# A change to a kernel

A Trainium2 kernel in raw Bass. Each change is traced through the code before it is run; then its result is given, and at the end why.

## The inputs

From the reference program:

~~~python
D_MODEL = 1024
BATCH = 1
SEQ = 256
DEPTH = 1
PLE_DIM = 256
EPS = 1e-6
ROPE_THETA = 10000.0
MOBA_HEADS = 8
MOBA_HEAD_DIM = 64
MOBA_BLOCK = 256
MOBA_TOPK = 3
MOBA_Q_CHUNK = 16
MOBA_WIDTH = MOBA_HEADS * MOBA_HEAD_DIM
MLA_HEADS = 8
MLA_Q_LORA = 256
MLA_KV_LORA = 128
MLA_NOPE_DIM = 64
MLA_ROPE_DIM = 32
MLA_V_DIM = 64
MLA_QK_DIM = MLA_NOPE_DIM + MLA_ROPE_DIM
MLA_WIDTH = MLA_HEADS * MLA_V_DIM
MLA_Q_BLOCK = 128
N_EXPERTS = 32
TOP_K = 4
D_EXPERT = 1024
SWIGLU_LIMIT = 7.0
SWIGLU_ALPHA = 1.702
EXPERT_ROW_BLOCK = 128
IN_SPLITS = (MOBA_WIDTH, MOBA_WIDTH, MOBA_WIDTH, MLA_Q_LORA, MLA_KV_LORA, MLA_ROPE_DIM, D_MODEL, D_MODEL)
D_IN = 3 * MOBA_WIDTH + MLA_Q_LORA + MLA_KV_LORA + MLA_ROPE_DIM + 2 * D_MODEL
DEPTH_2 = 2
CONV_WIDTH = D_MODEL // 2
CONV_HEADS = 8
CONV_K = 3
POOL_WIDTH = D_MODEL // 2
POOL_WINDOWS = (2, 4, 8, 16)
POOL_GROUPS = len(POOL_WINDOWS)
POOL_GROUP_DIM = POOL_WIDTH // POOL_GROUPS
MIX_WIDTH = CONV_WIDTH + POOL_WIDTH
def setup_inputs(seed=0):
    out = dict(first_inputs(seed))
    for name, value in second_inputs(seed + 1).items():
        if name != "x":
            out[name + "_2"] = value
    return out
def setup_inputs(seed=0):
    import zlib
    import numpy as np
    out = dict(_drawn_inputs(seed))
    spreads = {}
    factors = {'moba_q_norm': 3.107,
     'moba_k_norm': 3.696,
     'mla_q_lat_norm': 6.933,
     'mla_kv_lat_norm': 4.156,
     'mla_q_norm': 2.918,
     'mla_k_norm': 4.051,
     'b_gate_up': 7.992,
     'b_down': 8.0,
     'g_ple': 39.664,
     'b_ada_2': 3.136,
     'g_post_2': 4.135}
    for name, (base, spread) in spreads.items():
        noise = np.random.default_rng([zlib.crc32(name.encode()), seed]).standard_normal(out[name].shape)
        drawn = base * np.exp(spread * noise) if base else spread * noise
        out[name] = __import__('jax').numpy.asarray(drawn.astype(out[name].dtype))
    for name, factor in factors.items():
        out[name] = (out[name] * factor).astype(out[name].dtype)
    return out
~~~

## The kernel

This version passes the check below. Parts that the changes do not touch are left out, as marked.

~~~python
import numpy as np
import concourse.bass as bass
from concourse import mybir
from contextlib import ExitStack
P = 128
S, D = 256, 1024
HALVES = S // P
KC = D // P
HEADS, HD = 8, 64
QL, KVL, ROPE, QK = 256, 128, 32, 96
NOPE, VD = 64, 64
E, TOPK, F = 32, 4, 1024
CAP = 64
ROUNDS = S // CAP
PCOLS = ROUNDS * E
EPS = 1e-6
LIMIT, ALPHA = 7.0, 1.702
THETA = 10000.0
LAYERS = 2
NORMS = 8
NEG = -1e30
POOL_WINDOWS = (2, 4, 8, 16)
PAD = 16
SLOTS = 12
SLOT = 2048
C_ID, C_BEFORE, C_ONES, C_SLOT = 0, P, 2 * P, 3 * P
C_CAUSAL = 4 * P
C_MCOS = C_CAUSAL + 3 * P
C_MSIN = C_MCOS + HALVES * HD
C_LCOS = C_MSIN + HALVES * HD
C_LSIN = C_LCOS + HALVES * ROPE
C_SEL = C_LSIN + HALVES * ROPE
C_THR = C_SEL + PCOLS
C_MHALF = C_THR + ROUNDS
NCONST = C_MHALF + 1
A_MIX, A_LAT, A_FFN, A_PLE = 0, 8, 11, 19
A_PRE, A_POST, A_CONV, A_PSC = 27, 43, 59, 83
NA = 91
B_ADA, B_C = 0, 48
NB = 56
def shape_constants():
# ... lines 42 to 45 left out
    c[:, C_SLOT:C_SLOT + P] = np.tile(np.arange(CAP), 2)
# ... lines 47 to 49 left out
    def rope(dim):
        half = dim // 2
        inv = np.float32(THETA) ** (-(np.arange(half, dtype=np.float32) / np.float32(half)))
        ang = np.arange(S, dtype=np.float32)[:, None] * inv[None, :].astype(np.float32)
        cos, sin = np.cos(ang), np.sin(ang)
        put = lambda a: a.reshape(HALVES, P, dim).transpose(1, 0, 2).reshape(P, HALVES * dim)
        return put(np.concatenate([cos, cos], 1)), put(np.concatenate([-sin, sin], 1))
# ... lines 57 to 64 left out
def build(nc, t, out):
    fp32, i32, u32 = mybir.dt.float32, mybir.dt.int32, mybir.dt.uint32
    ALU = mybir.AluOpType
    ACT = mybir.ActivationFunctionType
    AX = mybir.AxisListType.X
    V, G, A, T = nc.vector, nc.gpsimd, nc.scalar, nc.tensor
    ds = bass.ds
    ctx = ExitStack()
    with ctx:
        def sb(name, shape, dt=fp32):
            return ctx.enter_context(nc.sbuf_tensor(name, shape, dt))
        def sem(name):
            return ctx.enter_context(nc.semaphore(name))
        ring = sb("ring", [P, SLOTS, SLOT])
        X = sb("X", [P, HALVES, D])
        HN = sb("HN", [P, HALVES, D])
        HT = sb("HT", [P, KC, S])
# ... lines 82 to 87 left out
        mods = sb("mods", [P, LAYERS, 24])
# ... lines 89 to 94 left out
        ps = ctx.enter_context(nc.psum_tensor("ps", [P, 8, 512], fp32))
        def view(kb, n, pattern=None, **kw):
            a = arena[:, kb * 256:kb * 256 + n]
            return a.rearrange(pattern, **kw) if pattern else a
        ident = const[:, C_ID:C_ID + P]
        before = const[:, C_BEFORE:C_BEFORE + P]
# ... lines 101 to 120 left out
        SQ = view(56, HALVES * 768)
        vec_rows = view(56, 2 * P, "p (a b) -> p a b", a=2)
        SW = view(62, 1024)
# ... lines 124 to 135 left out
        pickw = view(28, HALVES * P, "p (a b) -> p a b", a=HALVES)
        esel = view(29, CAP)
        wo2 = view(0, KC * D, "p (a b) -> p a b", a=KC)
        W3 = PAD + S
        U = view(32, 4 * W3, "p (a b) -> p a b", a=4)
        WA = arena[:, 36 * 256 + 64:36 * 256 + 64 + 4 * W3].rearrange("p (a b) -> p a b", a=4)
        WB = arena[:, 40 * 256 + 128:40 * 256 + 128 + 4 * W3].rearrange("p (a b) -> p a b", a=4)
        diag, conv = WB[:, :, PAD:W3], WA[:, :, PAD:W3]
        PL, SG, T1, UA = [view(45 + 4 * i, D) for i in range(4)]
        Z = arena[:, 61 * 256:61 * 256 + 4 * (S + 2)].rearrange("p (a b) -> p a b", a=4)
        invw = arena[:, 65 * 256 + 32:65 * 256 + 32 + D]
        wpool = arena[:, 69 * 256 + 64:69 * 256 + 64 + 512].rearrange("p (a b) -> p a b", a=4)
        pin = view(45, HALVES * 256, "p (a b) -> p a b", a=HALVES)
        pT = view(47, 2 * S, "p (a b) -> p a b", a=2)
        yT3 = hn_flat.rearrange("p (a b) -> p a b", a=KC)
        TM = HALVES * HD
        mtab = [[tabs[:, (2 * i + j) * TM:(2 * i + j + 1) * TM] for j in range(2)] for i in range(2)]
        o = 4 * TM
        LT = HALVES * ROPE
        ltab = []
        for i in range(2):
            ltab.append([tabs[:, o + j * LT:o + (j + 1) * LT] for j in range(2)])
            o += 2 * LT
        g_mq, g_mk = gains[:, 0:HD], gains[:, HD:2 * HD]
        g_lq, g_lk = gains[:, 2 * HD:2 * HD + QK], gains[:, 2 * HD + QK:2 * HD + 2 * QK]
        b_rt = gains[:, 2 * HD + 2 * QK:2 * HD + 2 * QK + E]
# ... lines 162 to 169 left out
        down_done y_ready sc_ready sc_used
        pads_set ple_sums ple_sig x_ready
        l_sums l_hn l_pooled l_gp_sig l_gp_used l_gpz l_ga_sig l_conv l_diag l_ysum l_tmp l_step""".split()
        s = {n: sem(n) for n in names}
        ring1 = [sem(f"ring1_{i}") for i in range(SLOTS)]
        ring2 = [sem(f"ring2_{i}") for i in range(SLOTS)]
        ring3 = [sem(f"ring3_{i}") for i in range(SLOTS)]
        full1, moved1 = [sem(f"full1_{p}") for p in range(4)], [sem(f"moved1_{p}") for p in range(4)]
        full3, moved3 = [sem(f"full3_{p}") for p in range(4)], [sem(f"moved3_{p}") for p in range(4)]
        fullL, movedL = [sem(f"fullL_{p}") for p in range(4)], [sem(f"movedL_{p}") for p in range(4)]
        FIRST = 1
        def ordinals(uses):
            fills, moves, at = [0] * 4, [0] * 4, {}
            for name, p, chunks in uses:
                at[name] = (p, fills[p], moves[p], chunks)
                moves[p] += 1
                fills[p] += chunks is None
            return at, fills, moves
        N = None
        U1, _, _ = ordinals([("vec", 3, N), ("hT0", 0, N), ("hT1", 1, N), ("q", 2, 2), ("k", 3, 4), ("lat", 0, 6),
                             ("v", 1, 8), ("latT", 2, N), ("qm0", 3, N), ("qm1", 0, N), ("kv0", 1, N),
                             ("kv1", 2, N), ("ga0", 3, 10), ("ga1", 2, 12), ("qTa", 0, N), ("kTa", 1, N),
                             ("ada0", 0, N), ("gb0", 2, 14), ("gb1", 2, 16), ("qTb0", 2, N), ("qTb1", 0, N),
                             ("kTb0", 1, N), ("kTb1", 2, N), ("yTa", 2, N), ("yTb", 0, N),
                             ("A0", 1, 17), ("B0", 2, 18), ("A1", 3, 19), ("B1", 0, 20),
                             ("mT0", 1, N), ("mT1", 2, N), ("o0", 3, 22), ("o1", 0, 24),
                             ("fT0", 1, N), ("fT1", 2, N), ("rt", 3, N), ("ada1", 2, N), ("pos", 0, N)])
        U3, _, _ = ordinals([("pT", 2, N), ("pp0", 0, 1), ("pp1", 2, 1), ("hT0", 1, N), ("hT1", 3, N),
                             ("g0", 1, 3), ("g1", 3, 5)])
        UL, LF, LM = ordinals([("hT0", 0, N), ("hT1", 1, N), ("up", 2, 2), ("gp", 3, 4), ("ua", 0, 6), ("mix", 1, N),
                               ("ca", 2, 8), ("ba", 3, 10), ("ga", 0, 12), ("gpb", 1, N), ("y0", 2, N), ("y1", 3, N)])
        def filled(eng, name):
            p, fills, _, chunks = U1[name]
            if chunks:
                eng.wait_ge(s["chunk_used1"], chunks)
            else:
                eng.wait_ge(full1[p], fills + 1)
            return p
        def moved(eng, name):
            eng.wait_ge(moved1[U1[name][0]], U1[name][2] + 1)
            return U1[name][0]
        def free(pe, name):
            if U1[name][2]:
                pe.wait_ge(moved1[U1[name][0]], U1[name][2])
            return U1[name][0]
        def filled3(eng, name):
            p, fills, _, chunks = U3[name]
            if chunks:
                eng.wait_ge(s["chunk_used3"], chunks)
            else:
                eng.wait_ge(full3[p], fills + 1)
            return p
        def moved3_(eng, name):
            eng.wait_ge(moved3[U3[name][0]], U3[name][2] + 1)
            return U3[name][0]
        def filledL(eng, l, name):
            p, fills, _, chunks = UL[name]
            if chunks:
                eng.wait_ge(s["chunk_used3"], l * SLOTS + (PRE3 + chunks))
            else:
                eng.wait_ge(fullL[p], l * LF[p] + (fills + 1))
            return p
        def movedL_(eng, l, name):
            p, _, moves, _ = UL[name]
            eng.wait_ge(movedL[p], l * LM[p] + (moves + 1 + FIRST))
            return p
        def pair(p):
            return ps[:, 2 * p:2 * p + 2, :]
        def flat(p, n=1024, at=0):
            return ps[:, 2 * p:2 * p + 2, :].rearrange("p a b -> p (a b)")[:, at:at + n]
        def cols(a, i, l=None):
            return a[:, i:i + 1] if l is None else a[:, ds(l + i, 1)]
        mods_f = mods[:].rearrange("p a b -> p (a b)")
        def k_rows(w, r0, nk, c0, n):
            return w[0, r0:r0 + nk * P, c0:c0 + n].rearrange("(k p) n -> p k n", p=P)
# ... lines 245 to 247 left out
        LSTEPS = 22
# ... lines 249 to 265 left out
        GROUPL = [("up", 4), ("gp", 5), ("ua", 0), ("ca", 2), ("ba", 1), ("ga", 3)]
# ... lines 267 to 272 left out
        def slot(i, a, b):
            return ring[:, i % SLOTS, 0:a * b].rearrange("p (a b) -> p a b", a=a)
# ... lines 275 to 288 left out
            def expert(e, used):
                for j in range(SLOTS):
                    used(j)
                    if j < KC:
                        src = gu_v[ds(e, 1), j].rearrange("e p n -> (e p) n")
                        sp.dma_start(ring[:, j, :], src).then_inc(ring2[j], 16)
                    else:
                        src = dn_v[ds(e, 1), j - KC].rearrange("e p k n -> (e p) k n")
                        sp.dma_start(slot(j, 2, D), src).then_inc(ring2[j], 16)
# ... lines 298 to 322 left out
        def _(pool):
            for hf in range(2):
                G.memset(acc[0][:, hf, :], 0.0).then_inc(s[f"used_ada{hf}"], FIRST)
            for a in [s[n] for n in ("down_done", "scatT_done", "gu_used", "sc_used")] + movedL:
                pool.sem_inc(a, FIRST)
            pool.wait_ge(s["const_in"], 16)
            pool.wait_ge(s["gain_in"], 16 * 5)
            def b2(a, w):
                return a.unsqueeze(1).to_broadcast([P, HALVES, w])
            def hv(a):
                return a.rearrange("p (h w) -> p h w", h=HALVES)
            def table(dst, cos, sin, g, w):
                G.tensor_tensor(hv(dst[0]), hv(cos), b2(g, w), ALU.mult)
                h = w // 2
                G.tensor_tensor(hv(dst[1])[:, :, 0:h], hv(sin)[:, :, 0:h], b2(g[:, h:w], h), ALU.mult)
                return G.tensor_tensor(hv(dst[1])[:, :, h:w], hv(sin)[:, :, h:w], b2(g[:, 0:h], h), ALU.mult)
# ... lines 339 to 344 left out
            def power(w0, n):
                powers[0] += 1
                pool.wait_ge(s["pow_in"], powers[0])
                G.tensor_tensor(st[:, w0:w0 + n], st[:, w0:w0 + n],
                                const[:, C_MHALF:C_MHALF + 1].to_broadcast([P, n]),
                                ALU.pow).then_inc(s["pow_out"], 1)
            def ada(layer, k0, k1):
                with pool.Fori(layer * KC + k0, layer * KC + k1) as i:
                    for hf in range(2):
                        pool.wait_ge(s[f"used_ada{hf}"], i + FIRST)
                        pool.dma_start(ada_ring[layer][:, hf, :],
                                       ada_v[ds(i, 1), :, hf * 1536:hf * 1536 + 1536].rearrange("l p n -> (l p) n")
                                       ).then_inc(s[f"full_ada{hf}"], 16)
            power(0, 2)
            ada(0, 0, 3)
            power(0, 4)
            ada(0, 3, 4)
            power(16, 16)
            ada(0, 4, 6)
            power(32, 16)
            ada(0, 6, KC)
            power(16, 16)
            power(32, 16)
            pool.wait_ge(s["y_done"], 2)
            for hf in range(2):
                G.memset(acc[1][:, hf, :], 0.0).then_inc(s["acc1_cleared"], 1)
            ada(1, 0, KC)
            pool.wait_ge(s["chunk_used1"], N1)
            pool.dma_start(bias[0:E, 0:2 * F], t["b_gate_up"][0]).then_inc(s["bias_in"], 16)
            pool.dma_start(bias[0:E, 2 * F:2 * F + D], t["b_down"][0]).then_inc(s["bias_in"], 16)
            power(0, 2)
            pool.wait_ge(s["routed"], 1)
            pool.dma_start(pin, t["p"][0, 0].rearrange("(h p) n -> p h n", p=P)).then_inc(s["p_in"], 16)
            pool.dma_start(invw, t["inv_windows"]).then_inc(s["inv_in"], 16)
            for z, n in ((U, PAD), (WA, PAD), (WB, PAD), (Z, 2)):
                G.memset(z[:, :, 0:n], 0.0).then_inc(s["pads_set"], 1)
            power(0, 2)
            with pool.Fori(0, LAYERS) as l:
                pool.wait_ge(movedL[1], l * LM[1] + FIRST)
                pool.dma_start(wpool, t["w_pool_2"][ds(l, 1)].rearrange("l g c d -> c (l g) d")
                               ).then_inc(s["wpool_in"], 16)
                for i in range(2):
                    pool.wait_ge(s["pow_in"], l * 2 + (powers[0] + i + 1))
                    G.tensor_tensor(st[:, 0:2], st[:, 0:2], const[:, C_MHALF:C_MHALF + 1].to_broadcast([P, 2]),
                                    ALU.pow).then_inc(s["pow_out"], 1)
        @block.scalar
        def _(act):
            rows = [(t["g_mix"].rearrange("a (k n) -> (a k) n", n=P), 0, A_MIX),
                    (t["mla_q_lat_norm"].rearrange("a (k n) -> (a k) n", n=P), 0, A_LAT),
                    (t["mla_kv_lat_norm"].rearrange("a (k n) -> (a k) n", n=P), 0, A_LAT + 2),
# ... lines 395 to 414 left out
            A.copy(colA[:], ps[:, 2 * p, 0:NA])
            A.copy(colB[:], ps[:, 2 * p + 1, 0:NB]).then_inc(moved1[p], 1)
            act.wait_ge(moved1[p], 1)
            A.activation(st[:, 100:108], colB[:, B_C:B_C + KC], ACT.Sigmoid).then_inc(s["c_sigmoid"], 1)
            def scaled(p, done, dst, n, gain):
                for i in range(n):
                    last = A.activation(dst(i), flat(p, S, i * S), ACT.Copy, scale=gain(i))
                last.then_inc(done[p], 1)
            for j in range(2):
                scaled(filled(act, f"hT{j}"), moved1, lambda i: HT[:, 4 * j + i, :], 4,
                       lambda i: cols(colA, A_MIX + 4 * j + i))
            def move(name, dst, src):
                p = filled(act, name)
                A.copy(dst, src(p)).then_inc(moved1[p], 1)
            move("q", moba[0], pair)
            move("k", moba[1], pair)
# ... lines 431 to 434 left out
            for h in range(HALVES):
                p = filled(act, f"qm{h}")
                A.activation(qm[:, h, :], flat(p, 768), ACT.Copy, scale=st[:, h:h + 1]).then_inc(moved1[p], 1)
            for h in range(HALVES):
                p = filled(act, f"kv{h}")
                A.activation(kv[:, h, :], flat(p), ACT.Copy, scale=st[:, 2 + h:3 + h]).then_inc(moved1[p], 1)
            for name, dst in (("qTa", qTa), ("kTa", kTa)):
                move(name, dst, lambda p: flat(p).rearrange("p (a b) -> p a b", a=4))
# ... lines 443 to 487 left out
            p = filled3(act, "pT")
            A.copy(pT, flat(p, 512).rearrange("p (a b) -> p a b", a=2)).then_inc(moved3[p], 1)
            for j in range(2):
                scaled(filled3(act, f"hT{j}"), moved3, lambda i: HT[:, 4 * j + i, :], 4,
# ... lines 492 to 495 left out
            for g in range(2):
                p = filled3(act, f"g{g}")
                if g:
                    act.wait_ge(s["l_tmp"], 1)
                for h in range(HALVES):
                    last = A.activation(SG[:, h * 512:h * 512 + 512], ps[:, 2 * p + h, :], ACT.Sigmoid,
                                        scale=st[:, h:h + 1])
                last.then_inc(moved3[p], 1)
            with act.Fori(0, LAYERS) as l:
                act.wait_ge(s["x_ready"], l + 1)
# ... lines 506 to 513 left out
                p = filledL(act, l, "up")
                act.wait_ge(s["pads_set"], 4)
                A.copy(U[:, :, PAD:W3], flat(p).rearrange("p (a b) -> p a b", a=4)).then_inc(movedL[p], 1)
                p = filledL(act, l, "gp")
                A.activation(SG, flat(p), ACT.Sigmoid).then_inc(s["l_gp_sig"], 1)
# ... lines 519 to 535 left out
        def _(dve):
            steps = [0]
            def run(ins):
                steps[0] += 1
                ins.then_inc(s["dve_step"], 1)
            def join():
                dve.wait_ge(s["dve_step"], steps[0])
            powers = [0]
            def power():
                powers[0] += 1
                dve.wait_ge(s["pow_out"], powers[0])
# ... lines 547 to 551 left out
            dve.wait_ge(s["c_sigmoid"], 1)
            cact = st[:, 108:116]
            run(V.tensor_tensor(cact, st[:, 100:108], colB[:, B_C:B_C + KC], ALU.mult))
            join()
            def ada(layer, k0, k1):
                with dve.Fori(k0, k1) as k:
                    for hf in range(2):
                        a, n = acc[layer][:, hf, :], layer * KC
                        dve.wait_ge(s[f"full_ada{hf}"], k * 16 + (n + 1) * 16)
                        dve.wait_ge(s[f"used_ada{hf}"], k + (n + FIRST))
                        V.scalar_tensor_tensor(a, ada_ring[layer][:, hf, :], cact[:, ds(k, 1)], a, ALU.mult,
                                               ALU.add).then_inc(s[f"used_ada{hf}"], 1)
            def mod_columns(l):
                p, m = filled(dve, f"ada{l}"), mods[:, l, :]
                V.tensor_tensor(m, ps[:, 2 * p, 0:24], colB[:, B_ADA + 24 * l:B_ADA + 24 * l + 24],
                                ALU.add).then_inc(moved1[p], 1)
                moved(dve, f"ada{l}")
                run(V.scalar_tensor_tensor(m[:, 8:16], m[:, 8:16], 1.0, colA[:, A_PRE + 8 * l:A_PRE + 8 * l + 8],
                                           ALU.add, ALU.mult))
                run(V.tensor_tensor(m[:, 16:24], m[:, 16:24], colA[:, A_POST + 8 * l:A_POST + 8 * l + 8], ALU.mult))
                join()
            def mean_squares(x, w, n0):
                xs = x.rearrange("p a (h d) -> p (a h) d", d=w)
                sq = SQ[:, 0:HALVES * HEADS * w].rearrange("p (a d) -> p a d", d=w)
                run(V.tensor_tensor(sq, xs, xs, ALU.mult))
                join()
                run(V.tensor_reduce(st[:, n0:n0 + 16], sq, AX, ALU.add))
                join()
                V.tensor_scalar(st[:, n0:n0 + 16], st[:, n0:n0 + 16], 1.0 / w, EPS, ALU.mult,
                                ALU.add).then_inc(s["pow_in"], 1)
            def unit_heads(x, w, n0):
                power()
                xs = x.rearrange("p a (h d) -> p (a h) d", d=w)
                run(V.tensor_tensor(xs, xs, st[:, n0:n0 + 16].unsqueeze(2).to_broadcast([P, 16, w]), ALU.mult))
                join()
            def rope(x, tab, w, done):
                h = w // 2
                sw = SW[:, 0:HALVES * HEADS * w].rearrange("p (a h d) -> p a h d", a=HALVES, h=HEADS)
# ... lines 590 to 596 left out
                join()
                V.tensor_tensor(x, x, sw, ALU.add).then_inc(s[done], 1)
                dve.wait_ge(s[done], 1)
            def four(x, d):
                return x.rearrange("p a (h d) -> p a h d", d=d)
            ada(0, 0, 2)
            dve.wait_ge(s["tables_done"], 1)
            def moba_ready(i, raw, done):
                moved(dve, raw)
                mean_squares(moba[i], HD, 16 + 16 * i)
                unit_heads(moba[i], HD, 16 + 16 * i)
                rope(four(moba[i], HD), mtab[i], HD, done)
            moved(dve, "lat")
            sq = SQ[:, 0:HALVES * 384].rearrange("p (a b) -> p a b", a=HALVES)
            run(V.tensor_tensor(sq, lat[:, :, 0:384], lat[:, :, 0:384], ALU.mult))
# ... lines 612 to 617 left out
            power()
            ada(0, 2, 3)
            moba_ready(0, "q", "q_ready")
            ada(0, 3, 5)
            moba_ready(1, "k", "k_ready")
            ada(0, 5, KC)
            moved(dve, "kv0")
            moved(dve, "kv1")
            kvh = kv.rearrange("p a (h d) -> p (a h) d", d=NOPE + VD)
            run(V.tensor_copy(km.rearrange("p a (h d) -> p (a h) d", d=QK)[:, :, 0:NOPE], kvh[:, :, 0:NOPE]))
            run(V.tensor_copy(four(km, QK)[:, :, :, NOPE:QK],
                              lat[:, :, 384:416].unsqueeze(2).to_broadcast([P, HALVES, HEADS, ROPE])))
            join()
            mod_columns(0)
            def mla_step(i):
                x, tag, g = ((qm, "mlaq_ready", g_lq), (km, "mlak_ready", g_lk))[i // 3]
                if i == 0:
                    moved(dve, "qm0")
                    moved(dve, "qm1")
                if i % 3 == 0:
                    mean_squares(x, QK, 16 + 16 * (i // 3))
                elif i % 3 == 1:
                    unit_heads(x, QK, 16 + 16 * (i // 3))
                else:
                    xs = x.rearrange("p a (h d) -> p (a h) d", d=QK)
                    run(V.tensor_tensor(xs[:, :, 0:NOPE], xs[:, :, 0:NOPE],
                                        g[:, 0:NOPE].unsqueeze(1).to_broadcast([P, 16, NOPE]), ALU.mult))
                    rope(four(x, QK)[:, :, :, NOPE:QK], ltab[i // 3], ROPE, tag)
            def score(h):
                b, scale = h % 2, (HD if h < HEADS else QK) ** -0.5
                bank = 2 * b
                dve.wait_ge(s["s_full"], h + 1)
# ... lines 650 to 661 left out
            def out_of_t(h):
                dve.wait_ge(s["t_full"], h + 1)
                if h >= 2:
                    dve.wait_ge(s["pv_done"], h - 1)
                V.tensor_copy(probT[:, h % 2, :], ps[:, 2 * (h % 2) + 1, 0:3 * P]).then_inc(s["t_free"], 1)
            def normalise(br):
                dve.wait_ge(s["pv_done"], HEADS * (br + 1))
                r = st[:, 64 + 16 * br:80 + 16 * br]
                run(V.reciprocal(r, r))
                join()
                V.tensor_tensor(HN[:, br, :].rearrange("p (a d) -> p a d", d=HD),
                                flat(3).rearrange("p (a d) -> p a d", d=HD),
                                r.unsqueeze(2).to_broadcast([P, 16, HD]), ALU.mult).then_inc(s["y_done"], 1)
# ... lines 675 to 686 left out
            for g in range(2):
                part = slice(g * 512, g * 512 + 512)
                ada(1, 2 * g, 2 * g + 2)
                p = filled(dve, f"A{g}")
                V.tensor_tensor(merged[:, :, part], gate[0][:, :, part], pair(p), ALU.mult).then_inc(moved1[p], 1)
                moved(dve, f"A{g}")
                p = filled(dve, f"B{g}")
                V.tensor_tensor(tmp, gate[1][:, :, part], pair(p), ALU.mult).then_inc(moved1[p], 1)
                moved(dve, f"B{g}")
                V.tensor_tensor(merged[:, :, part], merged[:, :, part], tmp, ALU.add).then_inc(s["merged_done"], 1)
                dve.wait_ge(s["merged_done"], g + 1)
            ada(1, 4, KC)
            for g in range(2):
                p = filled(dve, f"o{g}")
                part = X[:, :, g * 512:g * 512 + 512]
                V.tensor_tensor(part, part, pair(p), ALU.add).then_inc(moved1[p], 1)
            p = filled(dve, "fT1")
            for i in range(4):
                last = V.tensor_scalar(HT[:, 4 + i, :], flat(p, S, i * S), cols(colA, A_FFN + 4 + i), None, ALU.mult)
            last.then_inc(moved1[p], 1)
            dve.wait_ge(s["ffn_sums"], 2)
            V.tensor_scalar(st[:, 0:2], st[:, 0:2], 1.0 / D, EPS, ALU.mult, ALU.add).then_inc(s["pow_in"], 1)
# ... lines 709 to 712 left out
            for h in range(HALVES):
                last = V.scalar_tensor_tensor(lg[:, h, :], ps[:, 2 * p, h * E:h * E + E], st[:, h:h + 1], b_rt,
                                              ALU.mult, ALU.add)
            last.then_inc(moved1[p], 1)
            moved(dve, "rt")
            for h in range(HALVES):
# ... lines 719 to 752 left out
            pos = ps[:, 2 * p, 0:HALVES * E].rearrange("p (a b) -> p a b", a=HALVES)
            run(V.scalar_tensor_tensor(pm, pos, 1.0, mask, ALU.add, ALU.mult))
            run(V.tensor_reduce(st[:, 8:9], ps[:, 2 * p, 2 * E:3 * E], AX, ALU.max))
            run(V.memset(posm[:, :, PCOLS:PCOLS + 1], -1.0))
# ... lines 757 to 765 left out
            V.memset(scat, 0.0).then_inc(s["scat_ready"], 1)
            dve.wait_ge(s["routed"], 1)
            def pick_tokens(c, inc):
                for h in range(HALVES):
                    last = V.tensor_scalar(pick[:, h, :], slots[:, 0:CAP], posm[:, h, ds(c, 1)], None, ALU.is_equal)
                last.then_inc(s["pick_ready"], 1)
            def gathered():
                return V.tensor_tensor(xg, ps[:, 2, :].rearrange("p (a b) -> p a b", a=KC),
                                       colA[:, A_FFN:A_FFN + KC].unsqueeze(2).to_broadcast([P, KC, CAP]), ALU.mult)
            pick_tokens(0, 1)
            dve.wait_ge(s["gather_done"], 1)
            gathered().then_inc(s["xg_ready"], 1)
            mod_columns(1)
            extra = dve.value_load(nextra[0:1, 0:1], min_val=0, max_val=ROUNDS - 1)
            def add_scattered(n, h):
                dve.wait_ge(s["sc_ready"], n + 1)
                dve.wait_ge(s["sc_used"], n + FIRST)
                V.tensor_tensor(X[:, h, :], X[:, h, :], flat(3), ALU.add).then_inc(s["sc_used"], 1)
            with dve.Fori(0, extra * E + E) as i:
                dve.wait_ge(s["down_done"], i + FIRST)
                V.tensor_copy(esel[0:E, :], const[0:E, ds(i + C_SEL, 1)].to_broadcast([E, CAP])
                              ).then_inc(s["esel_ready"], 1)
                dve.wait_ge(s["scatT_done"], i + FIRST)
                for h in range(HALVES):
                    last = V.tensor_scalar(pickw[:, h, :], slots, posm[:, h, ds(i, 1)], wtok[:, h, ds(i, 1)],
# ... lines 791 to 814 left out
            for g in range(2):
                moved3_(dve, f"g{g}")
                p = filled3(dve, f"pp{g}")
                V.tensor_tensor(T1h, SG.rearrange("p (a b) -> p a b", a=HALVES), pair(p), ALU.mult
                                ).then_inc(s["l_tmp"], 1)
                dve.wait_ge(s["l_tmp"], g + 1)
                part = X[:, :, g * 512:g * 512 + 512]
                ins = V.tensor_tensor(part, part, T1h, ALU.add)
                if g:
                    ins.then_inc(s["x_ready"], 1)
                else:
                    run(ins)
                    join()
            P0 = powers[0]
            with dve.Fori(0, LAYERS) as l:
                nl = [0]
                def lrun(ins):
                    nl[0] += 1
                    ins.then_inc(s["l_step"], 1)
                def ljoin():
                    dve.wait_ge(s["l_step"], l * LSTEPS + nl[0])
                def lfilled(name):
                    return filledL(dve, l, name)
                def lmoved(name):
                    return movedL_(dve, l, name)
                dve.wait_ge(s["l_sums"], l * 2 + 2)
# ... lines 841 to 849 left out
                lmoved("up")
                dve.wait_ge(s["pads_set"], 4)
                def shifted(a, g0, by):
                    return a[:, g0:4, PAD - by:W3 - by]
                for dst, src, g0, by in ((WA, U, 0, 1), (WB, WA, 1, 2), (WA, WB, 2, 4), (WB, WA, 3, 8)):
# ... lines 855 to 861 left out
                ljoin()
                V.tensor_tensor(pl4, pl4, U[:, :, PAD:W3], ALU.subtract).then_inc(s["l_pooled"], 1)
                gp = mods_f[:, ds(l * 24 + 16, KC)].rearrange("p (a b) -> p a b", b=2)
                V.tensor_tensor(diag.rearrange("p a (b c) -> p a b c", b=2),
# ... lines 866 to 926 left out
        def _(pe):
            def chunk(n):
                pe.wait_ge(ring1[n % SLOTS], 16 * (n // SLOTS + 1))
            def features(p, src, n=4, w=P):
                for k in range(n):
                    for h in range(HALVES):
                        last = T.transpose(flat(p, P, k * S + h * P)[0:w], src(k, h), ident)
                return last
            pe.wait_ge(s["const_in"], 16)
            pe.wait_ge(s["vec_in"], 16 * 11)
            p = free(pe, "vec")
            T.transpose(ps[:, 2 * p, 0:NA], vec_rows[0:NA, 0, :], ident[0:NA, 0:NA])
            T.transpose(ps[:, 2 * p + 1, 0:NB], vec_rows[0:NB, 1, :], ident[0:NB, 0:NB]).then_inc(full1[p], 1)
            pe.wait_ge(s["hn_done"], 2)
            for j in range(2):
                p = free(pe, f"hT{j}")
                features(p, lambda k, h: HN[:, h, (4 * j + k) * P:(4 * j + k + 1) * P]).then_inc(full1[p], 1)
            def project(gi, kh, halves=(0, 1)):
                name, n, c = GROUP1[gi], col_groups[gi][1], 2 * gi + kh
                chunk(c)
                moved(pe, f"hT{kh}")
                p = free(pe, name)
                for h in halves:
                    for k in range(4):
                        last = T.matmul(ps[:, 2 * p + h, 0:n], HT[:, 4 * kh + k, h * P:h * P + P],
                                        slot(c, 4, n)[:, k, :], start=kh + k == 0, stop=4 * kh + k == KC - 1)
                if halves[-1]:
                    last.then_inc(s["chunk_used1"], 1)
            def ada_sums(l):
                p = free(pe, f"ada{l}")
                for hf in range(2):
                    pe.wait_ge(s[f"used_ada{hf}"], (l + 1) * KC + FIRST)
                for c in range(24):
                    last = T.matmul(ps[:, 2 * p, c:c + 1], acc[l][:, c // 12, c % 12 * P:c % 12 * P + P],
                                    ones[:, 0:1], start=True, stop=True)
                last.then_inc(full1[p], 1)
            for gi in range(4):
                for kh in range(2):
                    project(gi, kh)
            moved(pe, "lat")
            p = free(pe, "latT")
            features(p, lambda k, h: lat[:, h, k * P:k * P + P], 3).then_inc(full1[p], 1)
            moved(pe, "latT")
            pe.wait_ge(s["wuq_in"], 16)
            for h in range(HALVES):
                p = free(pe, f"qm{h}")
                for b, (c0, n) in enumerate(((0, 512), (512, 256))):
                    for k in range(2):
                        last = T.matmul(ps[:, 2 * p + b, 0:n], latT[k][:, h * P:h * P + P], wuq[:, k, c0:c0 + n],
                                        start=k == 0, stop=k == 1)
                last.then_inc(full1[p], 1)
            pe.wait_ge(s["wukv_in"], 16)
            for h in range(HALVES):
                p = free(pe, f"kv{h}")
                for b in range(2):
                    last = T.matmul(ps[:, 2 * p + b, :], latT[2][:, h * P:h * P + P], wukv[:, b * 512:b * 512 + 512],
                                    start=True, stop=True)
                last.then_inc(full1[p], 1)
            for gi in (4, 5):
                for kh in range(2):
                    project(gi, kh)
            for name, ready, x in (("qTa", "q_ready", moba[0]), ("kTa", "k_ready", moba[1])):
                pe.wait_ge(s[ready], 1)
                p = free(pe, name)
                features(p, lambda k, h: x[:, h, k * P:k * P + P]).then_inc(full1[p], 1)
            ada_sums(0)
            def scores(h):
                bank = 2 * (h % 2)
                if h < HEADS:
                    q, k = [a[64 * (h % 2):64 * (h % 2) + HD, h // 2, :] for a in (qTa, kTa)]
                else:
                    q, k = qTb[0:QK, h - HEADS, :], kTb[0:QK, h - HEADS, :]
                if h >= 2:
                    pe.wait_ge(s["s_free"], h - 1)
                T.matmul(ps[:, bank, 0:P], q[:, 0:P], k[:, 0:P], start=True, stop=True)
                T.matmul(ps[:, bank, P:3 * P], q[:, P:S], k, start=True, stop=True).then_inc(s["s_full"], 1)
            def transpose_probs(h):
                bank = 2 * (h % 2) + 1
                pe.wait_ge(s["prob_done"], h + 1)
                if h >= 2:
                    pe.wait_ge(s["t_free"], h - 1)
                for b in range(3):
                    last = T.transpose(ps[:, bank, b * P:b * P + P], prob[:, h % 2, b * P:b * P + P], ident)
                last.then_inc(s["t_full"], 1)
            def weigh_values(h):
                c = h % HEADS * HD
                def v(half):
                    if h < HEADS:
                        return moba[2][:, half, c:c + HD]
                    return kv[:, half, (h - HEADS) * (NOPE + VD) + NOPE:(h - HEADS + 1) * (NOPE + VD)]
                pt = probT[:, h % 2, :]
                pe.wait_ge(s["t_free"], h + 1)
                T.matmul(ps[:, 6, c:c + HD], pt[:, 0:P], v(0), start=True, stop=True)
                T.matmul(ps[:, 7, c:c + HD], pt[:, P:2 * P], v(0), start=True, stop=False)
                T.matmul(ps[:, 7, c:c + HD], pt[:, 2 * P:3 * P], v(1), start=False, stop=True
                         ).then_inc(s["pv_done"], 1)
# ... lines 1023 to 1034 left out
            for tag, ready, x in (("qTb", "mlaq_ready", qm), ("kTb", "mlak_ready", km)):
                pe.wait_ge(s[ready], 1)
                for j in range(2):
                    p = free(pe, f"{tag}{j}")
                    features(p, lambda k, h: x[:, h, (4 * j + k) * QK:(4 * j + k + 1) * QK], w=QK
                             ).then_inc(full1[p], 1)
            for name in ("qTb0", "qTb1", "kTb0", "kTb1"):
                moved(pe, name)
# ... lines 1043 to 1051 left out
            for br, name in enumerate(("yTa", "yTb")):
                pe.wait_ge(s["y_done"], br + 1)
                p = free(pe, name)
                if br:
                    pe.wait_ge(s["t_free"], 2 * HEADS)
                features(p, lambda k, h: HN[:, br, h * 512 + k * P:h * 512 + k * P + P]).then_inc(full1[p], 1)
            c = 2 * len(GROUP1)
            for g in range(2):
# ... lines 1060 to 1069 left out
            for j in range(2):
                pe.wait_ge(s["merged_done"], j + 1)
                p = free(pe, f"mT{j}")
                features(p, lambda k, h: merged[:, h, (4 * j + k) * P:(4 * j + k + 1) * P]).then_inc(full1[p], 1)
            for g in range(2):
                for kh in range(2):
                    chunk(c)
                    moved(pe, f"mT{kh}")
                    p = free(pe, f"o{g}")
                    for h in range(HALVES):
                        for k in range(4):
# ... lines 1081 to 1084 left out
            for g in range(2):
                moved(pe, f"o{g}")
            for j in range(2):
                p = free(pe, f"fT{j}")
                features(p, lambda k, h: X[:, h, (4 * j + k) * P:(4 * j + k + 1) * P]).then_inc(full1[p], 1)
            moved(pe, "fT0")
            moved(pe, "fT1")
            pe.wait_ge(s["wr_in"], 16)
            p = free(pe, "rt")
            for h in range(HALVES):
                for k in range(KC):
                    last = T.matmul(ps[:, 2 * p, h * E:h * E + E], HT[:, k, h * P:h * P + P], wr[:, k, :],
                                    start=k == 0, stop=k == KC - 1)
            last.then_inc(full1[p], 1)
            ada_sums(1)
            pe.wait_ge(s["mask_done"], 2)
            p = free(pe, "pos")
            T.matmul(ps[:, 2 * p, 0:E], before, mask[:, 0, :], start=True, stop=True)
            T.matmul(ps[:, 2 * p, E:2 * E], ones, mask[:, 0, :], start=True, stop=False)
            T.matmul(ps[:, 2 * p, E:2 * E], before, mask[:, 1, :], start=False, stop=True)
            T.matmul(ps[:, 2 * p, 2 * E:3 * E], ones, mask[:, 0, :], start=True, stop=False)
            T.matmul(ps[:, 2 * p, 2 * E:3 * E], ones, mask[:, 1, :], start=False, stop=True).then_inc(full1[p], 1)
            def gather():
                for k in range(KC):
                    for h in range(HALVES):
                        last = T.matmul(ps[:, 2, k * CAP:k * CAP + CAP], HN[:, h, k * P:k * P + P], pick[:, h, :],
                                        start=h == 0, stop=h == HALVES - 1)
                last.then_inc(s["gather_done"], 1)
            def scatter(h):
                for g in range(2):
                    last = T.matmul(ps[:, 6 + g, :], scat[64 * g:64 * g + CAP, h, :], yslot[64 * g:64 * g + CAP, :],
                                    start=True, stop=True)
                last.then_inc(s["sc_ready"], 1)
            def side_by_side(bank, lhsT, w, start, stop):
                for g in range(2):
                    last = T.matmul(ps[64 * g:64 * g + CAP, bank, :], lhsT, w(g), start=start, stop=stop)
                return last
            pe.wait_ge(s["hn2_done"], 2)
            pe.wait_ge(s["pick_ready"], 1)
            gather()
            moved(pe, "ada1")
            pe.wait_ge(s["bias_in"], 32)
            extra = pe.value_load(nextra[0:1, 0:1], min_val=0, max_val=ROUNDS - 1)
            with pe.Fori(0, extra * E + E) as i:
                pe.wait_ge(s["xg_ready"], i + 1)
                pe.wait_ge(s["gu_used"], i + FIRST)
                for k in range(KC):
                    pe.wait_ge(ring2[k], i * 16 + 16)
                    side_by_side(0, xg[:, k, :], lambda g: ring[:, k, g * 512:g * 512 + 512], k == 0, False)
                    side_by_side(1, xg[:, k, :], lambda g: ring[:, k, F + g * 512:F + g * 512 + 512], k == 0, False
                                 ).then_inc(s["chunk_used2"], 1)
                    if k == 2:
                        pe.wait_ge(s["y_ready"], i + FIRST)
# ... lines 1138 to 1174 left out
            p = U3["pT"][0]
            features(p, lambda k, h: pin[:, h, k * P:k * P + P], 2).then_inc(full3[p], 1)
            moved3_(pe, "pT")
            pe.wait_ge(ring3[0], 16)
            for g in range(2):
                p = U3[f"pp{g}"][0]
                for h in range(HALVES):
                    for k in range(2):
                        last = T.matmul(ps[:, 2 * p + h, :], pT[:, k, h * P:h * P + P],
                                        slot(0, 2, D)[:, k, g * 512:g * 512 + 512], start=k == 0, stop=k == 1)
            last.then_inc(s["chunk_used3"], 1)
            pe.wait_ge(s["sc_used"], extra * (2 * E) + (2 * E + 2 + FIRST))
            for j in range(2):
                p = U3[f"hT{j}"][0]
                features(p, lambda k, h: X[:, h, (4 * j + k) * P:(4 * j + k + 1) * P]).then_inc(full3[p], 1)
            moved3_(pe, "hT0")
            moved3_(pe, "hT1")
            for g in range(2):
                p = U3[f"g{g}"][0]
                for kh in range(2):
                    c = 1 + 2 * g + kh
                    pe.wait_ge(ring3[c], 16)
                    for h in range(HALVES):
                        for k in range(4):
                            last = T.matmul(ps[:, 2 * p + h, :], HT[:, 4 * kh + k, h * P:h * P + P],
                                            slot(c, 4, 512)[:, k, :], start=kh + k == 0, stop=4 * kh + k == KC - 1)
                    last.then_inc(s["chunk_used3"], 1)
            with pe.Fori(0, LAYERS) as l:
                def lfree(name):
                    p, _, moves, _ = UL[name]
                    pe.wait_ge(movedL[p], l * LM[p] + (moves + FIRST))
                    return p
                pe.wait_ge(s["l_hn"], l * 2 + 2)
                for j in range(2):
                    p = lfree(f"hT{j}")
                    features(p, lambda k, h: HN[:, h, (4 * j + k) * P:(4 * j + k + 1) * P]).then_inc(fullL[p], 1)
                movedL_(pe, l, "hT0")
                movedL_(pe, l, "hT1")
                def group(i):
                    p = lfree(GROUPL[i][0])
                    n = [PRE3 + 2 * i, PRE3 + 2 * i + 1]
                    for m in n:
                        pe.wait_ge(ring3[m % SLOTS], l * 16 + 16 * (m // SLOTS + 1))
                    for c in range(4):
                        for k in range(KC):
                            last = T.matmul(flat(p, S, c * S), slot(n[k // 4], 4, 512)[:, k % 4, c * P:c * P + P],
                                            HT[:, k, :], start=k == 0, stop=k == KC - 1)
                            if c == 3 and k % 4 == 3:
                                last.then_inc(s["chunk_used3"], 1)
# ... lines 1224 to 1255 left out
_INS = ["x", "p", "g_mix", "w_in", "moba_q_norm", "moba_k_norm", "mla_q_lat_norm", "w_uq", "mla_kv_lat_norm", "w_ukv",
# ... lines 1257 to 1259 left out
def kernel(**inputs):
# ... lines 1261 to 1267 left out
    for name, a in [(n, inputs[n]) for n in _INS] + [("consts", consts), ("inv_windows", inv)]:
        a = _np.ascontiguousarray(a)
        arrays[f"in_{name}_dram"] = a
        t[name] = nc.dram_tensor(f"in_{name}_dram", a.shape, _mybir.dt.from_np(a.dtype), kind="ExternalInput").ap()
    out = nc.dram_tensor("out_dram", (1, S, D), _mybir.dt.float32, kind="ExternalOutput").ap()
# ... lines 1273 to 1276 left out
~~~

## The check

Each version is built for the chip and then run in the instruction-level simulator with its race detector on. The run must end, and the outputs must be finite and agree with the reference within bounds. A version can fail by a data race, a semaphore race, a deadlock, NaN or inf, wrong values, a read of memory that it has not written, or a refusal by the build. The simulator fills memory that was never written with NaN and refuses most reads of bytes that still belong to an earlier tile. The race detector takes semaphore waits and drains, with what follows from them, as order. Queue order serves between TensorE's matmuls and transposes, except in the row-tile case below; on another engine it does not order a compute instruction's write after an earlier compute instruction's read, whatever the distance. It also counts as data races, when nothing orders them, two engines on one PSUM bank and 32-partition quadrant, reads included; two matmuls from different row tiles of one tiling mode into one bank and quadrant; and two Pool instructions in which different Q7 cores both read or both write the same 16 partitions, the cores being counted from each operand's start partition. A wait on an engine's compute instruction covers its earlier compute instructions. Most reads of SBUF or PSUM bytes last written under another tensor's name are refused, padding included.

## Change 1, to the kernel above

~~~diff
--- before.py
+++ after.py
@@ -145,8 +145,8 @@
         Z = arena[:, 61 * 256:61 * 256 + 4 * (S + 2)].rearrange("p (a b) -> p a b", a=4)
         invw = arena[:, 65 * 256 + 32:65 * 256 + 32 + D]
         wpool = arena[:, 69 * 256 + 64:69 * 256 + 64 + 512].rearrange("p (a b) -> p a b", a=4)
-        pin = view(45, HALVES * 256, "p (a b) -> p a b", a=HALVES)
-        pT = view(47, 2 * S, "p (a b) -> p a b", a=2)
+        pin = view(57, HALVES * 256, "p (a b) -> p a b", a=HALVES)
+        pT = view(59, 2 * S, "p (a b) -> p a b", a=2)
         yT3 = hn_flat.rearrange("p (a b) -> p a b", a=KC)
         TM = HALVES * HD
         mtab = [[tabs[:, (2 * i + j) * TM:(2 * i + j + 1) * TM] for j in range(2)] for i in range(2)]
@@ -193,9 +193,9 @@
                              ("kTb0", 1, N), ("kTb1", 2, N), ("yTa", 2, N), ("yTb", 0, N),
                              ("A0", 1, 17), ("B0", 2, 18), ("A1", 3, 19), ("B1", 0, 20),
                              ("mT0", 1, N), ("mT1", 2, N), ("o0", 3, 22), ("o1", 0, 24),
-                             ("fT0", 1, N), ("fT1", 2, N), ("rt", 3, N), ("ada1", 2, N), ("pos", 0, N)])
+                             ("fT0", 1, N), ("fT1", 2, N), ("rt", 3, N), ("pos", 0, N)])
         U3, _, _ = ordinals([("pT", 2, N), ("pp0", 0, 1), ("pp1", 2, 1), ("hT0", 1, N), ("hT1", 3, N),
-                             ("g0", 1, 3), ("g1", 3, 5)])
+                             ("g0", 1, 3), ("g1", 3, 5), ("ada1", 0, N)])
         UL, LF, LM = ordinals([("hT0", 0, N), ("hT1", 1, N), ("up", 2, 2), ("gp", 3, 4), ("ua", 0, 6), ("mix", 1, N),
                                ("ca", 2, 8), ("ba", 3, 10), ("ga", 0, 12), ("gpb", 1, N), ("y0", 2, N), ("y1", 3, N)])
         def filled(eng, name):
@@ -376,9 +376,12 @@
             pool.wait_ge(s["routed"], 1)
             pool.dma_start(pin, t["p"][0, 0].rearrange("(h p) n -> p h n", p=P)).then_inc(s["p_in"], 16)
             pool.dma_start(invw, t["inv_windows"]).then_inc(s["inv_in"], 16)
-            for z, n in ((U, PAD), (WA, PAD), (WB, PAD), (Z, 2)):
+            for z, n in ((U, PAD), (Z, 2)):
                 G.memset(z[:, :, 0:n], 0.0).then_inc(s["pads_set"], 1)
             power(0, 2)
+            filled3(pool, "ada1")
+            for z in (WA, WB):
+                G.memset(z[:, :, 0:PAD], 0.0).then_inc(s["pads_set"], 1)
             with pool.Fori(0, LAYERS) as l:
                 pool.wait_ge(movedL[1], l * LM[1] + FIRST)
                 pool.dma_start(wpool, t["w_pool_2"][ds(l, 1)].rearrange("l g c d -> c (l g) d")
@@ -561,11 +564,11 @@
                         dve.wait_ge(s[f"used_ada{hf}"], k + (n + FIRST))
                         V.scalar_tensor_tensor(a, ada_ring[layer][:, hf, :], cact[:, ds(k, 1)], a, ALU.mult,
                                                ALU.add).then_inc(s[f"used_ada{hf}"], 1)
-            def mod_columns(l):
-                p, m = filled(dve, f"ada{l}"), mods[:, l, :]
+            def mod_columns(l, p, done, n):
+                m = mods[:, l, :]
                 V.tensor_tensor(m, ps[:, 2 * p, 0:24], colB[:, B_ADA + 24 * l:B_ADA + 24 * l + 24],
-                                ALU.add).then_inc(moved1[p], 1)
-                moved(dve, f"ada{l}")
+                                ALU.add).then_inc(done[p], 1)
+                dve.wait_ge(done[p], n)
                 run(V.scalar_tensor_tensor(m[:, 8:16], m[:, 8:16], 1.0, colA[:, A_PRE + 8 * l:A_PRE + 8 * l + 8],
                                            ALU.add, ALU.mult))
                 run(V.tensor_tensor(m[:, 16:24], m[:, 16:24], colA[:, A_POST + 8 * l:A_POST + 8 * l + 8], ALU.mult))
@@ -628,7 +631,7 @@
             run(V.tensor_copy(four(km, QK)[:, :, :, NOPE:QK],
                               lat[:, :, 384:416].unsqueeze(2).to_broadcast([P, HALVES, HEADS, ROPE])))
             join()
-            mod_columns(0)
+            mod_columns(0, filled(dve, "ada0"), moved1, U1["ada0"][2] + 1)
             def mla_step(i):
                 x, tag, g = ((qm, "mlaq_ready", g_lq), (km, "mlak_ready", g_lk))[i // 3]
                 if i == 0:
@@ -775,7 +778,6 @@
             pick_tokens(0, 1)
             dve.wait_ge(s["gather_done"], 1)
             gathered().then_inc(s["xg_ready"], 1)
-            mod_columns(1)
             extra = dve.value_load(nextra[0:1, 0:1], min_val=0, max_val=ROUNDS - 1)
             def add_scattered(n, h):
                 dve.wait_ge(s["sc_ready"], n + 1)
@@ -825,6 +827,7 @@
                 else:
                     run(ins)
                     join()
+            mod_columns(1, filled3(dve, "ada1"), moved3, 1)
             P0 = powers[0]
             with dve.Fori(0, LAYERS) as l:
                 nl = [0]
@@ -952,14 +955,13 @@
                                         slot(c, 4, n)[:, k, :], start=kh + k == 0, stop=4 * kh + k == KC - 1)
                 if halves[-1]:
                     last.then_inc(s["chunk_used1"], 1)
-            def ada_sums(l):
-                p = free(pe, f"ada{l}")
+            def ada_sums(l, p, full):
                 for hf in range(2):
                     pe.wait_ge(s[f"used_ada{hf}"], (l + 1) * KC + FIRST)
                 for c in range(24):
                     last = T.matmul(ps[:, 2 * p, c:c + 1], acc[l][:, c // 12, c % 12 * P:c % 12 * P + P],
                                     ones[:, 0:1], start=True, stop=True)
-                last.then_inc(full1[p], 1)
+                last.then_inc(full[p], 1)
             for gi in range(4):
                 for kh in range(2):
                     project(gi, kh)
@@ -989,7 +991,7 @@
                 pe.wait_ge(s[ready], 1)
                 p = free(pe, name)
                 features(p, lambda k, h: x[:, h, k * P:k * P + P]).then_inc(full1[p], 1)
-            ada_sums(0)
+            ada_sums(0, free(pe, "ada0"), full1)
             def scores(h):
                 bank = 2 * (h % 2)
                 if h < HEADS:
@@ -1096,7 +1098,6 @@
                     last = T.matmul(ps[:, 2 * p, h * E:h * E + E], HT[:, k, h * P:h * P + P], wr[:, k, :],
                                     start=k == 0, stop=k == KC - 1)
             last.then_inc(full1[p], 1)
-            ada_sums(1)
             pe.wait_ge(s["mask_done"], 2)
             p = free(pe, "pos")
             T.matmul(ps[:, 2 * p, 0:E], before, mask[:, 0, :], start=True, stop=True)
@@ -1122,7 +1123,6 @@
             pe.wait_ge(s["hn2_done"], 2)
             pe.wait_ge(s["pick_ready"], 1)
             gather()
-            moved(pe, "ada1")
             pe.wait_ge(s["bias_in"], 32)
             extra = pe.value_load(nextra[0:1, 0:1], min_val=0, max_val=ROUNDS - 1)
             with pe.Fori(0, extra * E + E) as i:
@@ -1199,6 +1199,8 @@
                             last = T.matmul(ps[:, 2 * p + h, :], HT[:, 4 * kh + k, h * P:h * P + P],
                                             slot(c, 4, 512)[:, k, :], start=kh + k == 0, stop=4 * kh + k == KC - 1)
                     last.then_inc(s["chunk_used3"], 1)
+            pe.wait_ge(s["l_tmp"], 1)
+            ada_sums(1, U3["ada1"][0], full3)
             with pe.Fori(0, LAYERS) as l:
                 def lfree(name):
                     p, _, moves, _ = UL[name]
~~~

### Trace

1. The diff, hunk by hunk:
- `pin` moves from KiB 45 to 57 and `pT` from 47 to 59 of `arena`.
- `ada1` leaves `U1` (pair 2) and joins `U3` (pair 0).
- Pool clears the pads of `U` and `Z` early, and those of `WA` and `WB` after `filled3(pool, "ada1")`.
- `mod_columns` takes the pair, a semaphore list and a count. The layer 0 call is rewritten. The layer 1 call moves from before the expert loop to just before the layer loop, on `moved3`.
- `ada_sums` takes the pair and the list. The layer 1 call moves to after the `g1` projection, behind `pe.wait_ge(s["l_tmp"], 1)`.
- `moved(pe, "ada1")` before the expert loop goes.

2. Ordinals of `U1`. Does dropping `ada1` shift a later count? On pair 2 it was the last entry, after `fT1`. The only name after it is `pos`, on pair 0. Nothing on pair 2 follows, so no printed count moves. For `ada0` the call passes `U1["ada0"][2] + 1`, the same number that `moved` used.

3. Ordinals of `U3`. On pair 0, `pp0` has chunks 1, so it raises moves but not fills. `ada1` gets fills 0 and `filled3` waits for `full3[0] >= 1`. The other `full3` increments printed are `pT` (pair 2), `hT0` (1) and `hT1` (3). So `full3[0]` reaches 1 only by the last adaLN matmul. The table's move ordinal would ask for 2, but the call passes the literal 1. `pp0` is consumed with `l_tmp`, not `moved3[0]`, so 1 is the value that arrives. `g0` and `g1`, on pairs 1 and 3, keep theirs.

4. PSUM bank 0 before the sums. Who last used pair 0? PE wrote `pp0` there, and DVE reads `pair(0)` at g=0 in the product that increments `l_tmp`. PE waits for `l_tmp >= 1`, thus after that read. DVE at g=1 reads pair 2, banks 4 and 5. ACT reads pairs 1 and 3 for `g0` and `g1`. The 24 matmuls write columns 0 to 23 of bank 0, each with `start=True, stop=True`. No other engine is in the bank.

5. PSUM bank 0 after the sums. In the layer loop, `lfree("hT0")` asks `movedL[0] >= 0 + FIRST`, which Pool's early increment satisfies. It says nothing of DVE's read of `ada1`. Is anything else in the way? PE first waits for `l_hn >= 2`. The loop's normalisation needs `pow_out`, Pool's loop gives that after `pow_in`, and DVE raises `pow_in` inside its own loop, after `mod_columns(1, ...)`. There DVE has already waited on `moved3[0] >= 1`. Some of the lines that raise `l_hn` are left out, but Pool's printed `powers[0] + i + 1` waits need DVE's increments, so the overwrite of bank 0 follows the read by that chain.

6. The removed PE wait before experts. `moved(pe, "ada1")` covered pair 2's reader. Pair 2's reader is now DVE for `fT1`, and PE executes both `moved` calls before the router. The DVE reads of `rt` and `pos` precede `pick_ready`, which PE still awaits before `gather()`. Expert use of pairs 0, 2 and 3 is ordered behind them.

7. Deadlock. Pool stops at `full3[0] >= 1`. That needs `used_ada >= 2 * 8 + 1 = 17`, reached when DVE ends `ada(1, 4, KC)`, and `l_tmp >= 1`, which needs `g0` moved by ACT. The power for the PLE norm stands before Pool's new wait. ACT's `g1` also needs only `l_tmp >= 1`, and PE's `g1` matmuls precede its own new wait. DVE's `x_ready` comes before its wait for `full3[0]`. PE's `ada_sums` needs nothing from ACT's `g1`. No cycle arises.

8. `pads_set`. Both printed readers ask for 4. Pool gives U 1, Z 2, WA 3, WB 4. No reader can pass with two of them, and the four come from one engine. Pool's remaining work in the loop has the `wpool` load and two powers for each layer; at l=0 they come after the late memsets and nobody upstream of `full3[0]` needs them.

9. Lifetime of `acc[1]`. It now lives through the experts. Its address is left out. It holds 2 * 1536 words, 12 KiB. The moved pads suggest it covers `WA` (36.25 to 40.5) and `WB` (40.5 to 44.75), and the moved `pin` suggests the range up to 48 or 49. `U`'s early pads end at 32 KiB + 832 words, 35.25 KiB. `Z` starts at 61. `SG` starts at 49 and ACT writes it before the sums finish; a 12 KiB block from 36 or 37 ends at or below 49. The experts can hardly write there, since the passing code put pads, `pin` and `pT` in 36.25 to 49 while they run. `PL` at 45 is written by DVE in the loop after `filled3`.

10. New home of `pin` and `pT`, 57 to 61. Printed neighbours are `SQ` (56 to 62), used by the head norms long before `routed`, `vec_rows`, read at the start, and `UA`. `T1` ends at 57. `UA` is written inside the layer loop, after PE has passed the `pp` matmuls. DMA fills `pin` behind `routed`, PE reads it for `pT`, and ACT writes `pT`, all SBUF. Could an expert buffer, `bias`, or the square outputs of `ple_sums` lie in 57 to 61? Those addresses are left out, and nothing printed places one there.

11. `mods` for layer 1. Its readers are the loop at l=1, behind DVE's joins and the power chain. DVE's `run` count moves from before the expert loop to after it; `join` follows in the same program order, so its totals agree. The first tensor op reads PSUM and `colB`, legal for VectorE.

12. Weighing. The orders on bank 0 close both ways, counts agree, and no cycle is seen. The riskiest new access is the `pin` load into 57 to 59 while the experts run; printed neighbours close it by `pool.wait_ge(s["routed"], 1)`. Next is the sums' write into bank 0, closed by `l_tmp >= 1`. A hidden arena neighbour would show as a data race or as wrong values. The forecast is a pass, with that reserve.

Verdict before the run: it passes the check (chance of passing: 70 in 100).

### Result

The version passed the check.

## Why change 1 passed

A near version deadlocked:

~~~text
DeadlockException: Deadlock detected!
simulate(): machine quiescent with 8 timeline(s) still parked — deadlock:
  The program has branches, so an instruction said to be still to come may never run.
  Core 0: DVE is stuck at I-1576 (TensorScalarPtr, kernel.py:572): moved3_0 (Sem233) is 1 and must be >= 2. Everything found on this core that adds to it has run; DVE I-1574 (TensorTensor, kernel.py:569) is the last in program order.
  Core 0: SP is stuck at I-420 (DMACopy, kernel.py:313): chunk_used3 (Sem148) is 5 and must be >= 6. PE I-2914 (Matmult, kernel.py:1222) would add 1, but comes 48 instructions after I-3277, where PE is stuck; 11 more instructions would add to it.
[cut]
~~~

From that version to this one:

~~~diff
--- before.py
+++ after.py
@@ -565,9 +565,9 @@
                         V.scalar_tensor_tensor(a, ada_ring[layer][:, hf, :], cact[:, ds(k, 1)], a, ALU.mult,
                                                ALU.add).then_inc(s[f"used_ada{hf}"], 1)
-            def mod_columns(l, p, done):
+            def mod_columns(l, p, done, n):
                 m = mods[:, l, :]
                 V.tensor_tensor(m, ps[:, 2 * p, 0:24], colB[:, B_ADA + 24 * l:B_ADA + 24 * l + 24],
                                 ALU.add).then_inc(done[p], 1)
-                dve.wait_ge(done[p], (U3["ada1"] if l else U1["ada0"])[2] + 1)
+                dve.wait_ge(done[p], n)
                 run(V.scalar_tensor_tensor(m[:, 8:16], m[:, 8:16], 1.0, colA[:, A_PRE + 8 * l:A_PRE + 8 * l + 8],
                                            ALU.add, ALU.mult))
@@ -632,5 +632,5 @@
                               lat[:, :, 384:416].unsqueeze(2).to_broadcast([P, HALVES, HEADS, ROPE])))
             join()
-            mod_columns(0, filled(dve, "ada0"), moved1)
+            mod_columns(0, filled(dve, "ada0"), moved1, U1["ada0"][2] + 1)
             def mla_step(i):
                 x, tag, g = ((qm, "mlaq_ready", g_lq), (km, "mlak_ready", g_lk))[i // 3]
@@ -828,5 +828,5 @@
                     run(ins)
                     join()
-            mod_columns(1, filled3(dve, "ada1"), moved3)
+            mod_columns(1, filled3(dve, "ada1"), moved3, 1)
             P0 = powers[0]
             with dve.Fori(0, LAYERS) as l:
~~~

The change could most easily break where one PSUM pair's two counters are numbered. In `U3`, `("pp0", 0, 1)` and `("ada1", 0, N)` share pair 0. `ordinals` adds one move per entry, so `U3["ada1"][2]` is 1. But `pp0` is retired by `.then_inc(s["l_tmp"], 1)`, never by `moved3[0]`. The only add to `moved3[0]` is layer 1's `.then_inc(done[p], 1)`, so the semaphore ends at 1. This version passes the literal 1, and `dve.wait_ge(done[p], n)` is met.

The near version waited for `U3["ada1"][2] + 1`, which is 2. Its message agrees: `moved3_0` is 1 and must be >= 2, and DVE I-1574, the TensorTensor, is the last that adds. DVE never enters its layer loop. PE is stuck at I-3277 (likely the `l_hn` wait), and SP lacks a sixth `chunk_used3`.

The rule comes from the code and the message: a threshold must be no higher than the sum of the increments really made to its semaphore; a higher one is never met if nothing more adds to the semaphore.

The bank itself is safe. `pe.wait_ge(s["l_tmp"], 1)` puts the sums after DVE's read of `pp0`. Bank 0 is reused only after `l_hn`, which likely depends, through the power exchange, on DVE having passed its wait. The early wait before the experts could go because pair 2 no longer carries `ada1`.

The trace in hindsight. The forecast was right. Step 3 decided it: the table would ask for 2, while 1 arrives.

Step 7 is false in "also needs only `l_tmp >= 1`": `filled3(act, "g1")` first asks `chunk_used3 >= 5`. No cycle follows, since those matmuls precede PE's new wait.

Step 9 is false in listing `pT` as placed there "while they run": the transposes that feed it come after PE's expert loop.

Step 9 also guesses the address of `acc[1]`. Step 10 rests on left-out expert buffers and `UA` writers, and step 5 on left-out lines that raise `l_hn`. The pass settles these doubts for the simulator only; a chip was not run.

To carry over. When a use moves to another ordinal table, count the increments its semaphore really receives, because an earlier entry on that pair may be retired through a different semaphore, and compare that count with the threshold waited for.
